# Two-layer trunk with convolution, latent attention and routed mixture of experts

A Trainium2 kernel in raw Bass, and a series of changes to it. Each change is traced through the code, then its result is given.

The kernel runs a two-layer trunk on 1024 tokens of width 1024: a gated 31-tap convolution layer, a latent-attention layer, and after each a 16-expert mixture whose rows are sorted by expert into 128-row blocks in `sorted_rows`. Each engine has its own program. TensorE does the matmuls and transposes into the eight banks of `ps`, ScalarE the table functions, many PSUM copies and the expert-row DMAs, VectorE the elementwise work, GpSimd the roots and the indirect DMAs, and the sync engine the weight loads. Order between engines comes only from hand-written semaphores, with counts built mostly from the channel block `c`, the token tile `i` or the expert block `b`. In the expert loop one block passes through gate, up, `hid`, `hidT`, down, `y_sb` and a store back to `sorted_rows`, and the limits of each expert's blocks are read from `starts` at run time.

## The inputs

The reference program's inputs, by name, type and shape:

~~~text
x: float32 [1, 1024, 1024]
c: float32 [1, 1024]
positions: int32 [1, 1024]
ada_w: float32 [2, 1024, 6144]
ada_b: float32 [2, 6144]
norm1_g: float32 [2, 1024]
norm2_g: float32 [2, 1024]
conv_w_in: float32 [1, 1024, 2048]
conv_b_in: float32 [1, 2048]
conv_w_dw: float32 [1, 31, 1024]
conv_b_dw: float32 [1, 1024]
conv_ln_g: float32 [1, 1024]
conv_ln_b: float32 [1, 1024]
conv_w_out: float32 [1, 1024, 1024]
kv_in_g: float32 [1024]
w_dkv: float32 [1024, 320]
kv_norm_g: float32 [256]
w_ukv: float32 [256, 2048]
w_dq: float32 [1, 1024, 384]
q_norm_g: float32 [1, 384]
w_uq: float32 [1, 384, 1536]
w_o: float32 [1, 1024, 1024]
router_w: float32 [1024, 16]
router_b: float32 [16]
exp_w_gate: float32 [2, 16, 1024, 512]
exp_w_up: float32 [2, 16, 1024, 512]
exp_w_down: float32 [2, 16, 512, 1024]
final_g: float32 [1024]
~~~

## The kernel

This version passes the check below. Parts that the changes do not touch are left out, as marked.

~~~python
from contextlib import ExitStack
import concourse.bass as bass
import numpy as np
from concourse import mybir
F32 = mybir.dt.float32
I32 = mybir.dt.int32
ALU = mybir.AluOpType
ACT = mybir.ActivationFunctionType
AX_X = mybir.AxisListType.X
P = 128
D = 1024
S = 1024
KD = D // P
NT = S // P
HALF = 512
TAPS = 31
PAD = TAPS - 1
NH = 8
NOPE = 128
ROPE = 64
QR = 384
KVR = 256
NE = 16
NG = 4
EPG = NE // NG
DE = 512
EPS = 1e-6
NEG = -1e30
ATTN_SCALE = 1.0 / float(np.sqrt(NOPE + ROPE))
MAX_BLOCKS = 2 * S // P + NE
ROW_BLOCKS = MAX_BLOCKS + 2
VEC_ROWS = [("c", 8), ("norm1_g", 16), ("norm2_g", 16), ("kv_in_g", 8), ("conv_b_in", 16), ("conv_b_dw", 8),
            ("conv_ln_g", 8), ("conv_ln_b", 8), ("kv_norm_g", 2), ("q_norm_g", 3)]
COL = {}
# ... lines 35 to 38 left out
NVEC = _at
COL_ADA_B = 96
COL_DW = 192
DW_ROWS = TAPS * KD // 2
COL_POS = COL_DW + 2 * DW_ROWS
NCOL = COL_POS + NT
ADA_Q = 4
ADA_CHUNKS = 2 * 6 * ADA_Q
ADA_FIRST = 2 * ADA_Q
ADA_PER_C = (ADA_CHUNKS - ADA_FIRST) // KD
ADA_SLOTS = 5
TWO_PI = 2 * np.pi
C1 = 6.28125
C2 = float(np.float32(np.float16(TWO_PI - C1)))
C3 = float(TWO_PI - C1 - C2)
ROUND = 1.5 * 2.0 ** 23
def build_trunk(nc, a, out):
    sorted_rows = nc.dram_tensor("sorted_rows", (ROW_BLOCKS * P, D), F32, kind="Internal").ap()
    x_mid = nc.dram_tensor("x_mid", (S, D), F32, kind="Internal").ap()
    with ExitStack() as ctx:
        def sb(name, *shape, dt=F32):
            return ctx.enter_context(nc.sbuf_tensor(name, [P, *shape], dt))
        def sem(name):
            return ctx.enter_context(nc.semaphore(name))
        def sems(name, n):
            return [sem(f"{name}{i}") for i in range(n)]
        ident = sb("ident", P)
# ... lines 66 to 93 left out
        ps = ctx.enter_context(nc.psum_tensor("ps", [P, 8, HALF], F32))
        base = -(-nc.sbuf_base // 64) * 64
        room = (nc.sbuf_usable_end - base) // 4
        def at(name, offset, *shape, dt=F32):
            assert offset + int(np.prod(shape)) <= room, (name, offset, shape, room)
            return nc.alloc_sbuf_tensor_at(name, [P, *shape], dt, offset=base + 4 * offset)
# ... lines 100 to 151 left out
        probsT = [xflat[:, 2048 + S * u:2048 + S * (u + 1)].rearrange("p (a b) -> p a b", b=P) for u in range(2)]
        consts_ok, vec_in, vec_T, vec_ok, c_ok = sem("consts_ok"), sem("vec_in"), sem("vec_T"), sem("vec_ok"), sem("c_ok")
        x_in = sems("x_in", 2)
        misc_in, zero_ok, zeroed = sem("misc_in"), sem("zero_ok"), sem("zeroed")
        ada_in, ada_used = sems("ada_in", ADA_SLOTS), sem("ada_used")
        mod_first, mod_ok = sem("mod_first"), sem("mod_ok")
        win_in, wout_in = sems("win_in", 2), sem("wout_in")
        pool_own, dve_own = sem("pool_own"), sem("dve_own")
        ssq_ok, rstd_ok, xn_ok = sem("ssq_ok"), sem("rstd_ok"), sem("xn_ok")
        in_T, hT_ok = sem("in_T"), sem("hT_ok")
        uv_ready, sig_ok, uv_free, tap_done = sem("uv_ready"), sem("sig_ok"), sem("uv_free"), sem("tap_done")
        conv_T, conv_ev = sem("conv_T"), sem("conv_ev")
        ln_ok, ln_rstd, vn_ok, vn_T, vT_ok, mix_ok, mixed = (sem("ln_ok"), sem("ln_rstd"), sem("vn_ok"), sem("vn_T"), sem("vT_ok"),
                                                             sem("mix_ok"), sem("mixed"))
        diag_ok, row_ps, row_ok = sem("diag_ok"), sem("row_ps"), sem("row_ok")
        ang_ok, trig_ok = sem("ang_ok"), sem("trig_ok")
        weights_in = [sems(f"{w}_in", 2) for w in ("w_gate", "w_up", "w_down")]
# ... lines 169 to 171 left out
                def s(n):
                    return sem(f"{n}_l{l}")
# ... lines 174 to 179 left out
                self.gate, self.up, self.silu = s("m_gate"), s("m_up"), s("m_silu")
                self.hid, self.hid_T, self.hidT, self.down = s("m_hid"), s("m_hid_T"), s("m_hidT"), s("m_down")
                self.y, self.y_out, self.all_out = s("m_y"), s("m_y_out"), s("m_all_out")
                self.got, self.got_base = rows_got, l * 16 * NT // 2
                self.half, self.x = s("m_half"), s("m_x")
        layers = [Layer(0), Layer(1)]
        mid_out, mid_in, out_done = sem("mid_out"), sems("mid_in", 2), sems("out_done", 2)
        aw_in = sems("aw_in", 6)
        folded = sem("folded")
        a_xn, a_T1, a_xnT, a_qin, a_M, a_ss, a_r, a_nrm, a_T2, a_ev2, a_R, a_qr, a_T3, a_ev3 = (
            sem(f"a_{n}") for n in ("xn", "T1", "xnT", "qin", "M", "ss", "r", "nrm", "T2", "ev2", "R", "qr", "T3", "ev3"))
        k_ps, k_ev, v_ps, v_ev, q_ps, q_ev = (sem(n) for n in ("k_ps", "k_ev", "v_ps", "v_ev", "q_ps", "q_ev"))
        s_ok, nb_ok, p_ok, pT_ps, pT_a, pT_v, o_ps, o_ok, o_T, oT_a, oT_v, m_ps, m_ev = (
            sem(n) for n in ("s_ok", "nb_ok", "p_ok", "pT_ps", "pT_a", "pT_v", "o_ps", "o_ok", "o_T", "oT_a", "oT_v", "m_ps", "m_ev"))
        f_r, f_ok = sem("f_r"), sem("f_ok")
        UNITS = [(i, h) for i in range(NT) for h in range(NH)]
        WO_ORDER = [4, 5, 6, 7, 0, 1, 2, 3]
        def col(name, k, n=1):
            return cols[:, COL[name] + k:COL[name] + k + n]
        def mod(l, comp, k, n=1):
            at0 = l * 48 + comp * 8 + k
            return modc[:, at0:at0 + n]
        def banks(b):
            return ps[:, b:b + 2, :].rearrange("p b c -> p (b c)")
        def ada_src(g):
            l, q = divmod(g, 6 * ADA_Q)
            return a["ada_w"][l].rearrange("(k p) n -> p k n", p=P)[:, :, q * 256:(q + 1) * 256].rearrange(
                "p k (t n) -> p k t n", n=P)
# ... lines 208 to 210 left out
        def _(sp):
# ... lines 212 to 222 left out
            for i in range(NT):
                sp.dma_start(xr[:, i, :], xsrc[i]).then_inc(x_in[i // 4], 16)
            def load_ada(g):
                if g >= ADA_SLOTS:
                    sp.wait_ge(ada_used, g - ADA_SLOTS + 1)
                sp.dma_start(ada_w[g % ADA_SLOTS][:], ada_src(g)).then_inc(ada_in[g % ADA_SLOTS], 16)
# ... lines 229 to 233 left out
            for c in range(KD):
                if c >= 2:
                    sp.wait_ge(uv_ready, 2 * (c - 1))
                for g in range(2):
                    sp.dma_start(w_in[c % 2][:, :, g, :], w_in_src[c][:, :, g, :]).then_inc(win_in[c % 2], 16)
                for g in range(ADA_FIRST + ADA_PER_C * c, ADA_FIRST + ADA_PER_C * (c + 1)):
                    load_ada(g)
            sp.wait_ge(ada_used, ADA_CHUNKS)
            sp.dma_start(w_out[:], a["conv_w_out"][0].rearrange("(k p) d -> p k d", p=P)).then_inc(wout_in, 16)
            def load_expert(m, e, u):
                l = m.l
                for n, (name, dst) in enumerate((("exp_w_gate", w_gate), ("exp_w_up", w_up), ("exp_w_down", w_down))):
                    src = a[name][l].rearrange("e (k p) n -> e p k n", p=P)[e]
                    sp.dma_start(dst[u][:], src).then_inc(m.w_in[n][u], 16)
            def load_experts(m):
                sp.wait_ge(m.plan, 1)
                with sp.Fori(1, NE // 2) as e2:
                    for u in range(2):
                        behind = sp.value_load(starts[0:1, bass.ds(2 * e2 + (u - 1), 1)], min_val=1, max_val=MAX_BLOCKS)
                        l = m.l
                        for n, (name, dst) in enumerate((("exp_w_gate", w_gate), ("exp_w_up", w_up), ("exp_w_down", w_down))):
                            sp.wait_ge((m.gate, m.up, m.down)[n], behind)
                            src = a[name][l].rearrange("e (k p) n -> e p k n", p=P)
                            src = src[bass.ds(2 * e2 + u, 1)].rearrange("e p k n -> p (e k) n")
                            sp.dma_start(dst[u][:], src).then_inc(m.w_in[n][u], 16)
            m = layers[0]
            sp.wait_ge(uv_ready, 2 * KD)
            load_expert(m, 0, 0)
            sp.wait_ge(mixed, NT)
            load_expert(m, 1, 1)
            load_experts(m)
            for i in range(NT):
                sp.wait_ge(m.x, i + 1)
                sp.dma_start(x_mid[i * P:(i + 1) * P, :], xr[:, i, :]).then_inc(mid_out, 16)
            sp.dma_start(w_dkv[:], a["w_dkv"].rearrange("(k p) n -> p k n", p=P)).then_inc(aw_in[0], 16)
            sp.dma_start(w_dq[:], a["w_dq"][0].rearrange("(k p) n -> p k n", p=P)).then_inc(aw_in[1], 16)
# ... lines 270 to 276 left out
            m = layers[1]
            sp.wait_ge(mid_out, 16 * NT)
            sp.wait_ge(a_xn, NT)
            for n, i in enumerate(WO_ORDER):
                if n == 4:
                    sp.wait_ge(o_ps, len(UNITS))
                sp.dma_start(xr[:, i, :], x_mid[i * P:(i + 1) * P, :]).then_inc(mid_in[n // 4], 16)
            load_expert(m, 0, 0)
            sp.wait_ge(m_ps, 2 * NT)
            load_expert(m, 1, 1)
            load_experts(m)
            sp.wait_ge(m.scattered, 16 * 2 * NT)
            sp.wait_ge(m.all_out, 1)
            sp.dma_start(final_row[:], a["final_g"].partition_broadcast(P)).then_inc(misc_in, 16)
            dst = out[0].rearrange("(t p) d -> t p d", p=P)
            for i in range(NT):
                sp.wait_ge(f_ok, i + 1)
                sp.dma_start(dst[i], fin[i % 2][:]).then_inc(out_done[i % 2], 16)
            for u in range(2):
                sp.wait_ge(out_done[u], 16 * NT // 2)
        @block.gpsimd
        def _(pool):
            own = Count(pool, pool_own)
            for t, v in ((ident, 0.0), (before, 1.0), (ones, 1.0), (causal, 0.0), (neghalf, -0.5)):
                own.chain(nc.gpsimd.memset(t[:], v))
            nc.gpsimd.affine_select(out=ident[:], in_=ident[:], compare_op=ALU.not_equal, fill=1.0, base=0,
# ... lines 303 to 307 left out
            nc.gpsimd.memset(zero[:], 0.0).then_inc(zero_ok, 1)
            def root(dst, src, scale, done):
                own.chain(nc.gpsimd.tensor_scalar(dst, src, scale, EPS, ALU.mult, ALU.add))
                nc.gpsimd.tensor_tensor(dst, dst, neghalf[:, 0:dst.shape[1]], ALU.pow).then_inc(done, 1)
            pool.wait_ge(ssq_ok, NT)
            root(rstd[:], ssq[:], 1.0 / D, rstd_ok)
            pool.wait_ge(zero_ok, 1)
            pool.wait_ge(hT_ok, 2 * KD)
            pool.dma_start(sorted_rows.rearrange("a b -> (a b)").rearrange("(p r n) -> p r n", p=P, n=HALF),
                           zero[:].unsqueeze(1).to_broadcast([P, 2 * ROW_BLOCKS, HALF])).then_inc(zeroed, 16)
            pool.wait_ge(ln_ok, NT)
            root(rstd[:], mv[:, :, 1], 1.0, ln_rstd)
            def moe(m):
                pool.wait_ge(ssq_ok, NT * (2 + 2 * m.l))
                root(rstd[:], ssq[:], 1.0 / D, rstd_ok)
                pool.wait_ge(m.plan, 1)
                pool.wait_ge(zeroed, 16)
                for i in range(NT):
                    for d in (d_lo, d_hi):
                        pool.indirect_dma_start(sorted_rows, bass.IndirectOffsetOnAxis(ap=d[:, i:i + 1], axis=0), xn8[:, i, :],
                                                None).then_inc(m.scattered, 16)
                pool.wait_ge(m.all_out, 1)
                for i in range(NT):
                    for n, d in enumerate((d_lo, d_hi)):
                        buf = 2 * (i % 2) + n
                        if i >= 2:
                            pool.wait_ge(m.x, i - 1)
                        pool.indirect_dma_start(got[buf][:], None, sorted_rows, bass.IndirectOffsetOnAxis(ap=d[:, i:i + 1], axis=0)
                                                ).then_inc(m.got[buf], 16)
            moe(layers[0])
            pool.wait_ge(ssq_ok, NT * 3)
            root(rstd[:], ssq[:], 1.0 / D, rstd_ok)
            pool.wait_ge(aw_in[0], 16)
            for k in range(KD):
                nc.gpsimd.tensor_scalar(w_dkv[:, k, :], w_dkv[:, k, :], col("kv_in_g", k), None, ALU.mult).then_inc(folded, 1)
            def fold(src, name, k, dst, n_in):
                pool.wait_ge(src, n_in)
                nc.gpsimd.tensor_scalar(dst, dst, col(name, k), None, ALU.mult).then_inc(folded, 1)
            def q_input(i):
                pool.wait_ge(a_xnT, i + 1)
                if i >= 2:
                    pool.wait_ge(a_M, i - 1)
                for k in range(KD):
                    nc.gpsimd.tensor_scalar(qinT[i % 2][:, k, :], xnT[i % 2][:, k, :], gainc[:, 2, k:k + 1], mod(1, 0, k), ALU.mult,
                                            ALU.add).then_inc(a_qin, 1)
            def q_roots(i):
                pool.wait_ge(a_ss, i + 1)
                own.chain(nc.gpsimd.tensor_scalar(sm[:, 16:17], sm[:, 0:1], 1.0 / KVR, EPS, ALU.mult, ALU.add))
                own.chain(nc.gpsimd.tensor_scalar(sm[:, 17:18], sm[:, 1:2], 1.0 / QR, EPS, ALU.mult, ALU.add))
                nc.gpsimd.tensor_tensor(sm[:, 18:20], sm[:, 16:18], neghalf[:, 0:2], ALU.pow).then_inc(a_r, 1)
            q_input(0)
            for k in range(QR // P):
# ... lines 360 to 368 left out
            moe(layers[1])
            pool.wait_ge(ssq_ok, 5 * NT)
            root(rstd[:], ssq[:], 1.0 / D, f_r)
        @block.scalar
        def _(act_e):
# ... lines 374 to 376 left out
            def squares(i):
                if squared.n:
                    act_e.wait_ge(ssq_ok, squared.n)
                squared.n += 1
                nc.scalar.activation(scratch[:], xr[:, i, :], ACT.Square, accum_out=ssq[:, i:i + 1]).then_inc(ssq_ok, 1)
            for i in range(NT):
                act_e.wait_ge(x_in[i // 4], 64)
# ... lines 384 to 393 left out
            def gates(c):
                act_e.wait_ge(uv_ready, 2 * c + 2)
                for half in range(2):
                    nc.scalar.activation(sig[:, half, :], ps[:, 2 * half + 1, :], ACT.Sigmoid,
                                         bias=cols[:, bass.ds(c + (COL["conv_b_in"] + KD), 1)]).then_inc(sig_ok, 1)
            def conv_out(c):
                for half in range(2):
                    act_e.wait_ge(conv_T, 2 * c + half + 1)
                    nc.scalar.activation(v_tok[:, 4 * half:4 * half + 4, bass.ds(c * P, P)],
                                         ps[:, 4 + half, :].rearrange("p (t n) -> p t n", n=P), ACT.Copy).then_inc(conv_ev, 1)
            gates(0)
            with act_e.Fori(0, KD // 2 - 1) as j:
# ... lines 406 to 411 left out
            def gate_rows(l):
                for r in range(2):
                    act_e.wait_ge(row_ps, 2 * l + r + 1)
                    nc.scalar.activation(gate_row[:, r, :], banks(4 + 2 * r), ACT.Copy).then_inc(row_ok, 1)
# ... lines 416 to 427 left out
            def moe(m):
                l = m.l
                for i in range(NT):
                    act_e.wait_ge(m.T, i + 1)
                    if i >= 2:
                        act_e.wait_ge(m.logit, i - 1)
                    for k in range(KD):
                        nc.scalar.activation(h2T[i % 2][:, k, :], banks(2 * (i % 2))[:, k * P:(k + 1) * P], ACT.Identity,
                                             bias=mod(l, 3, k), scale=gainc[:, 2 * l + 1, k:k + 1]).then_inc(m.h2T, 1)
                act_e.wait_ge(m.logit, NT)
                nc.scalar.activation(rt[:, 0, :], ps[:, 6, 0:P], ACT.Sigmoid).then_inc(m.score, 1)
                act_e.wait_ge(m.plan, 1)
                act_e.wait_ge(m.scattered, 16 * 2 * NT)
                def load_rows(b):
                    act_e.dma_start(rows[:], sorted_rows[bass.ds(b * P, P), :]).then_inc(m.rows_in, 16)
                def modulate():
                    for k in range(KD):
                        nc.scalar.activation(rowsT[:, k, :], banks(2)[:, k * P:(k + 1) * P], ACT.Identity, bias=mod(l, 3, k),
                                             scale=gainc[:, 2 * l + 1, k:k + 1]).then_inc(m.rowsT, 1)
                load_rows(0)
                act_e.wait_ge(m.rows_T, 1)
                modulate()
                load_rows(1)
                with act_e.Fori(0, NE) as e:
                    first = act_e.value_load(starts[0:1, bass.ds(e, 1)], min_val=0, max_val=MAX_BLOCKS)
                    last = act_e.value_load(starts[0:1, bass.ds(e + 1, 1)], min_val=1, max_val=MAX_BLOCKS)
                    with act_e.Fori(first, last) as b:
                        act_e.wait_ge(m.gate, b + 1)
                        nc.scalar.activation(act[:], ps[:, 0, :], ACT.Silu).then_inc(m.silu, 1)
                        act_e.wait_ge(m.rows_T, b + 2)
                        act_e.wait_ge(m.up, b + 1)
                        modulate()
                        load_rows(b + 2)
                        act_e.wait_ge(m.y, b + 1)
                        act_e.dma_start(sorted_rows[bass.ds(b * P, P), :], y_sb[:]).then_inc(m.y_out, 16)
                total = act_e.value_load(starts[0:1, NE:NE + 1], min_val=NE, max_val=MAX_BLOCKS)
                act_e.wait_ge(m.y_out, 16 * total)
                act_e.wait_ge(m.rows_in, 16 * total + 32)
                nc.scalar.activation(sm[:, 40:41], sm[:, 40:41], ACT.Copy).then_inc(m.all_out, 1)
                for i in range(NT):
                    act_e.wait_ge(m.x, i + 1)
                    squares(i)
            moe(layers[0])
            gate_rows(1)
            def copy_xnT(i):
                act_e.wait_ge(a_T1, i + 1)
                if i >= 2:
                    act_e.wait_ge(a_M, i - 1)
                    act_e.wait_ge(a_qin, KD * (i - 1))
                nc.scalar.activation(xnT[i % 2][:].rearrange("p k n -> p (k n)"), banks(0), ACT.Copy).then_inc(a_xnT, 1)
            def latent_squares(i):
                act_e.wait_ge(a_M, i + 1)
                if i >= 1:
                    act_e.wait_ge(a_nrm, i)
                nc.scalar.activation(scratch[:, 0:KVR], ps[:, 2, 0:KVR], ACT.Square, accum_out=sm[:, 0:1])
                nc.scalar.activation(scratch[:, KVR:KVR + QR], ps[:, 3, 0:QR], ACT.Square, accum_out=sm[:, 1:2]).then_inc(a_ss, 1)
            def copy_latT(i):
                act_e.wait_ge(a_T2, i + 1)
                tok = slice(i * P, (i + 1) * P)
                nc.scalar.activation(latT[:, :, tok], ps[:, 4, 0:KVR].rearrange("p (k n) -> p k n", n=P), ACT.Copy).then_inc(a_ev2, 1)
                nc.scalar.activation(krT[:, tok], ps[:, 4, KVR:KVR + P], ACT.Copy).then_inc(a_ev2, 1)
                nc.scalar.activation(cqT[:, :, tok], ps[:, 5, 0:QR].rearrange("p (k n) -> p k n", n=P), ACT.Copy).then_inc(a_ev2, 1)
            def copy_qrT(i):
                act_e.wait_ge(a_T3, i + 1)
                nc.scalar.activation(qrT[:, :, i * P:(i + 1) * P], ps[:, 7, :].rearrange("p (k n) -> p k n", n=P),
                                     ACT.Copy).then_inc(a_ev3, 1)
# ... lines 494 to 503 left out
            for n in range(2 * NH):
                act_e.wait_ge(k_ps, n + 1)
                h, half = divmod(n, 2)
                nc.scalar.activation(kT[:, h, half * HALF:(half + 1) * HALF], ps[:, n % 2, :], ACT.Copy).then_inc(k_ev, 1)
            for n in range(2 * NH):
                act_e.wait_ge(q_ps, n + 1)
                h, half = divmod(n, 2)
                nc.scalar.activation(qT[:, h, half * HALF:(half + 1) * HALF], ps[:, 4 + n % 2, :], ACT.Copy).then_inc(q_ev, 1)
            for u, (i, h) in enumerate(UNITS):
                n = (i + 1) * P
                act_e.wait_ge(nb_ok, u + 1)
                nc.scalar.activation(probs[u % 2][:, 0:n], banks(2 * (u % 2))[:, 0:n], ACT.Exp, bias=sm[:, 4 + u % 4:5 + u % 4],
                                     scale=ATTN_SCALE, accum_out=sm[:, 8 + u % 4:9 + u % 4]).then_inc(p_ok, 1)
                act_e.wait_ge(pT_ps, u + 1)
                n = min(n, HALF)
# ... lines 519 to 530 left out
        def _(dve):
            own = Count(dve, dve_own)
            ch = own.chain
            V = nc.vector
            dve.wait_ge(vec_in, 16 * (len(VEC_ROWS) + 4))
            ch(V.tensor_copy(pos_rows_f[0:NT, :], pos_rows[0:NT, :]))
            V.memset(glu[:, 0:PAD], 0.0).then_inc(uv_free, 2)
            dve.wait_ge(vec_T, 1)
            ch(V.tensor_copy(cols[:, 0:NVEC], ps[:, 7, 0:NVEC]))
            V.tensor_copy(cols[:, COL_ADA_B:NCOL], ps[:, 7, COL_ADA_B:NCOL]).then_inc(vec_ok, 1)
            dve.wait_ge(vec_ok, 1)
            def normalise(dst, i):
                return V.tensor_scalar(dst, xr[:, i, :], rstd[:, i:i + 1], None, ALU.mult)
            dve.wait_ge(rstd_ok, 1)
# ... lines 545 to 556 left out
            PI = float(np.nextafter(np.float32(np.pi), np.float32(0)))
# ... lines 558 to 561 left out
            PER_C = 2 * TAPS + 2
            def taps(c, u):
                n = 0
                for half in range(2):
                    dve.wait_ge(sig_ok, 2 * c + half + 1)
                    V.scalar_tensor_tensor(glu[:, PAD + half * HALF:PAD + (half + 1) * HALF], ps[:, 2 * half, :],
                                           cols[:, bass.ds(c + COL["conv_b_in"], 1)], sig[:, half, :], ALU.add,
                                           ALU.mult).then_inc(uv_free, 1)
                dve.wait_ge(uv_free, 2 * c + 4)
                for t in range(TAPS):
                    w = cols[:, bass.ds(c + (COL_DW + t * KD), 1)]
                    for half in range(2):
                        src = glu[:, t + half * HALF:t + half * HALF + HALF]
                        dst = acc[u][:, half * HALF:(half + 1) * HALF]
                        if t == 0:
                            V.tensor_scalar(dst, src, w, cols[:, bass.ds(c + COL["conv_b_dw"], 1)], ALU.mult, ALU.add).then_inc(tap_done, 1)
                        else:
                            dve.wait_ge(tap_done, 2 * TAPS * c + (2 * t + half - 1))
                            V.scalar_tensor_tensor(dst, src, w, dst, ALU.mult, ALU.add).then_inc(tap_done, 1)
                dve.wait_ge(tap_done, 2 * TAPS * c + 2 * TAPS)
            with dve.Fori(0, KD // 2) as j:
                for u in range(2):
# ... lines 584 to 586 left out
            for l in range(2):
                for r, name in enumerate(("norm1_g", "norm2_g")):
                    if l or r:
                        ch(V.scalar_tensor_tensor(gainc[:, 2 * l + r, :], mod(l, 1 + 3 * r, 0, KD), 1.0, col(name, KD * l, KD), ALU.add, ALU.mult))
            V.memset(sm[:], 0.0).then_inc(mod_ok, 1)
            def gate_rows(l):
                for r in range(2):
                    if l or r:
                        dve.wait_ge(row_ps, 2 * l + r)
                    for k in range(KD):
                        V.tensor_scalar(scratch[:, k * P:(k + 1) * P], ident[:], mod(l, 2 + 3 * r, k), None, ALU.mult).then_inc(diag_ok, 1)
            dve.wait_ge(ssq_ok, NT)
            gate_rows(0)
            for i in range(NT):
                dve.wait_ge(conv_ev, 2 * KD)
                for half in range(2):
                    V.bn_stats(bst[:, 2 * i + half, :], v_tok[:, i, half * HALF:(half + 1) * HALF]).then_inc(dve_own, 1)
                    own.n += 1
            dve.wait_ge(dve_own, own.n)
            for i in range(NT):
                V.bn_aggr(mv[:, i, :], bst[:, 2 * i:2 * i + 2, :].rearrange("p a b -> p (a b)")).then_inc(ln_ok, 1)
            dve.wait_ge(ln_ok, NT)
            dve.wait_ge(ln_rstd, 1)
            def add_mixed(i, half, bank, ready, n, done):
                sl = slice(half * HALF, (half + 1) * HALF)
                dve.wait_ge(ready, n)
                ch(V.tensor_tensor(scratch[:, sl], ps[:, bank, :], gate_row[:, 0, sl], ALU.mult))
                V.tensor_tensor(xr[:, i, sl], xr[:, i, sl], scratch[:, sl], ALU.add).then_inc(done, 1)
            dve.wait_ge(row_ok, 2)
            for i in range(NT + 1):
                if i < NT:
                    V.tensor_scalar(v_tok[:, i, :], v_tok[:, i, :], mv[:, i, 0:1], rstd[:, i:i + 1], ALU.subtract, ALU.mult).then_inc(vn_ok, 1)
                if i:
                    for half in range(2):
# ... lines 621 to 623 left out
                        ch(V.tensor_tensor(xr[:, i - 1, sl], xr[:, i - 1, sl], mix_t[:, sl], ALU.add))
                    V.memset(sm[:, 41:42], 0.0).then_inc(mixed, 1)
            def moe(m):
                l = m.l
                dve.wait_ge(rstd_ok, 2 + 2 * l)
                for i in range(NT):
                    normalise(xn8[:, i, :], i).then_inc(m.xn, 1)
                dve.wait_ge(m.score, 1)
                s, sbias, rank, cmp_, mask, sM, work, pre, tot = (rt[:, n, :] for n in range(9))
                G = NT * NG
# ... lines 634 to 661 left out
                def by_expert(v):
                    return v.rearrange("p (t e) -> p t e", e=NE)
                def per_tile(v):
                    return v.unsqueeze(2).to_broadcast([P, NT, NE])
# ... lines 666 to 697 left out
                for d, w, dest in ((hi, w_hi, d_hi), (lo, w_lo, d_lo)):
                    ch(V.tensor_tensor(by_expert(work), by_expert(pre), per_tile(d), ALU.is_equal))
                    ch(V.tensor_tensor(work, work, sM, ALU.mult))
                    ch(V.tensor_reduce(w[:], by_expert(work), AX_X, ALU.add))
                    ch(V.tensor_tensor(w[:], w[:], rw, ALU.mult))
                    ch(V.tensor_scalar(dest[:], d, -1.0, None, ALU.add))
                V.memset(sm[:, 40:41], 0.0).then_inc(m.plan, 1)
                with dve.Fori(0, NE) as e:
                    first_b = dve.value_load(starts[0:1, bass.ds(e, 1)], min_val=0, max_val=MAX_BLOCKS)
                    last_b = dve.value_load(starts[0:1, bass.ds(e + 1, 1)], min_val=1, max_val=MAX_BLOCKS)
                    with dve.Fori(first_b, last_b) as b:
                        dve.wait_ge(m.silu, b + 1)
                        dve.wait_ge(m.up, b + 1)
                        V.tensor_tensor(hid[:], act[:], ps[:, 1, :], ALU.mult).then_inc(m.hid, 1)
                        dve.wait_ge(m.hid_T, b + 1)
                        V.tensor_copy(hidT[:].rearrange("p k n -> p (k n)"), ps[:, 4, :]).then_inc(m.hidT, 1)
                        dve.wait_ge(m.down, b + 1)
                        dve.wait_ge(m.y_out, b * 16)
                        V.tensor_tensor(y_sb[:], banks(5), gate_row[:, 1, :], ALU.mult).then_inc(m.y, 1)
                for i in range(NT):
                    for n, w in enumerate((w_lo, w_hi)):
                        buf = 2 * (i % 2) + n
                        dve.wait_ge(m.got[buf], m.got_base + 16 * (i // 2 + 1))
                        op = V.scalar_tensor_tensor(xr[:, i, :], got[buf][:], w[:, i:i + 1], xr[:, i, :], ALU.mult, ALU.add)
                        if n:
# ... lines 723 to 729 left out
            def norm_tile(i):
                if i >= 2:
                    dve.wait_ge(a_T1, i - 1)
                normalise(xn_t[i % 2][:], i).then_inc(a_xn, 1)
            def rotate(dst1, dst2, x1, x2, cs, sn, t):
                ch(V.tensor_tensor(t[0], x1, cs, ALU.mult))
                ch(V.tensor_tensor(t[1], x2, sn, ALU.mult))
                ch(V.tensor_tensor(dst1, t[0], t[1], ALU.subtract))
                ch(V.tensor_tensor(t[0], x1, sn, ALU.mult))
                ch(V.tensor_tensor(t[1], x2, cs, ALU.mult))
                ch(V.tensor_tensor(dst2, t[0], t[1], ALU.add))
            def latents(i):
# ... lines 742 to 748 left out
                def both(v):
                    return v.unsqueeze(1).to_broadcast([P, 2, R2])
                t = [rope_t[:, n, 0:2, :] for n in range(2)]
                rotate(twice[:, 0], twice[:, 1], both(ps[:, 2, KVR:KVR + R2]), both(ps[:, 2, KVR + R2:KVR + ROPE]),
                       both(cosr[:, i, :]), both(sinr[:, i, :]), t)
                V.tensor_scalar(cqn[u][:].rearrange("p a b -> p (a b)"), ps[:, 3, 0:QR], sm[:, 19:20], None, ALU.mult).then_inc(a_nrm, 1)
            def rotate_q(i):
                u = i % 2
                R2 = ROPE // 2
                if i >= 2:
                    dve.wait_ge(a_T3, i - 1)
                dve.wait_ge(a_R, i + 1)
                x = ps[:, 6, :].rearrange("p (h n) -> p h n", n=ROPE)
                def heads(v):
                    return v.unsqueeze(1).to_broadcast([P, NH, R2])
                rotate(qro[u][:, :, 0:R2], qro[u][:, :, R2:], x[:, :, 0:R2], x[:, :, R2:], heads(cosr[:, i, :]), heads(sinr[:, i, :]),
                       [rope_t[:, 2 + n] for n in range(2)])
                V.memset(sm[:, 42:43], 0.0).then_inc(a_qr, 1)
            dve.wait_ge(trig_ok, 2)
            norm_tile(0)
# ... lines 769 to 780 left out
            def maxima(u):
                i, h = UNITS[u]
                n = (i + 1) * P
                s = banks(2 * (u % 2))
                dve.wait_ge(s_ok, u + 1)
                ch(V.tensor_tensor(s[:, i * P:n], s[:, i * P:n], causal[:], ALU.add))
                ch(V.tensor_reduce(sm[:, 12 + u % 2:13 + u % 2], s[:, 0:n], AX_X, ALU.max))
                V.tensor_scalar(sm[:, 4 + u % 4:5 + u % 4], sm[:, 12 + u % 2:13 + u % 2], -ATTN_SCALE, None, ALU.mult).then_inc(nb_ok, 1)
            def outputs(u):
                i, h = UNITS[u]
                dve.wait_ge(p_ok, u + 1)
                ch(V.reciprocal(sm[:, 20 + u % 2:21 + u % 2], sm[:, 8 + u % 4:9 + u % 4]))
                dve.wait_ge(o_ps, u + 1)
                V.tensor_scalar(scratch[:, h * P:(h + 1) * P], ps[:, 6 + u % 2, 0:P], sm[:, 20 + u % 2:21 + u % 2], None, ALU.mult).then_inc(o_ok, 1)
            def out_T(i):
                dve.wait_ge(o_T, i + 1)
                V.tensor_copy(qT[:, 4:8, i * P:(i + 1) * P], ps[:, 7, :].rearrange("p (k n) -> p k n", n=P)).then_inc(oT_v, 1)
# ... lines 798 to 810 left out
                    outputs(u - 2)
            out_T(NT - 1)
            for n, i in enumerate(WO_ORDER):
                for half in range(2):
                    sl = slice(half * HALF, (half + 1) * HALF)
                    dve.wait_ge(m_ps, 2 * n + half + 1)
                    dve.wait_ge(mid_in[n // 4], 64)
                    ch(V.tensor_tensor(mix_t2[:, sl], ps[:, 2 * (n % 2) + half, :], gate_row[:, 0, sl], ALU.mult))
                    V.tensor_tensor(xr[:, i, sl], xr[:, i, sl], mix_t2[:, sl], ALU.add).then_inc(m_ev, 1)
                dve.wait_ge(m_ev, 2 * n + 2)
            moe(layers[1])
            dve.wait_ge(f_r, 1)
            dve.wait_ge(misc_in, 64)
            for i in range(NT):
                if i >= 2:
                    dve.wait_ge(out_done[i % 2], 16 * (i // 2))
                V.scalar_tensor_tensor(fin[i % 2][:], xr[:, i, :], rstd[:, i:i + 1], final_row[:], ALU.mult, ALU.mult).then_inc(f_ok, 1)
        @block.tensor
        def _(pe):
            def T(dst, src, n=P):
                return nc.tensor.transpose(dst, src, ident[0:n, 0:n])
            def mm(dst, w, x, first, last):
                return nc.tensor.matmul(dst, w, x, start=first, stop=last)
            pe.wait_ge(consts_ok, 3)
# ... lines 835 to 840 left out
            T(ps[:, 7, COL_POS:COL_POS + NT], pos_rows_f[0:NT, :], NT).then_inc(vec_T, 1)
            def ada(slot, n_in, dst):
                pe.wait_ge(ada_in[slot], n_in)
                for t in range(2):
                    for k in range(KD):
                        last = mm(dst(t), ada_w[slot][:, k, t, :], c_col[:, k:k + 1], k == 0, k == KD - 1)
                last.then_inc(ada_used, 1)
# ... lines 848 to 859 left out
            def conv_in(c, u):
                pe.wait_ge(win_in[u], (c - u) * 16 + 32)
                for half in range(2):
                    pe.wait_ge(uv_free, 2 * c + half + 1)
                    for g in range(2):
                        for k in range(KD):
                            last = mm(ps[:, 2 * half + g, :], w_in[u][:, k, g, :], hT[:, k, half * HALF:(half + 1) * HALF],
                                      k == 0, k == KD - 1)
                    last.then_inc(uv_ready, 1)
                for n in range(ADA_PER_C):
                    g = ADA_FIRST + n
                    ada(g % ADA_SLOTS, c * 16 + 16 * (g // ADA_SLOTS + 1),
                        lambda t: ps[:, 7, bass.ds(c * (2 * ADA_PER_C) + (2 * n + t), 1)])
            def conv_T_tile(c, u):
                pe.wait_ge(tap_done, 2 * TAPS * c + 2 * TAPS)
                pe.wait_ge(conv_ev, 2 * c)
                for half in range(2):
                    for t in range(4):
                        last = T(ps[:, 4 + half, t * P:(t + 1) * P], acc[u][:, (4 * half + t) * P:(4 * half + t + 1) * P])
                    last.then_inc(conv_T, 1)
            conv_in(0, 0)
            with pe.Fori(0, KD // 2 - 1) as j:
# ... lines 882 to 887 left out
            def gate_rows(l):
                for r in range(2):
                    for k in range(KD):
                        pe.wait_ge(diag_ok, KD * (2 * l + r) + k + 1)
                        last = mm(ps[:, 4 + 2 * r + k // 4, (k % 4) * P:(k % 4 + 1) * P], ones[:], scratch[:, k * P:(k + 1) * P], True, True)
                    last.then_inc(row_ps, 1)
            pe.wait_ge(mod_ok, 1)
            pe.wait_ge(conv_ev, 2 * KD)
            gate_rows(0)
            pe.wait_ge(row_ok, 2)
            pe.wait_ge(wout_in, 16)
            for i in range(NT + 1):
                if i < NT:
                    pe.wait_ge(vn_ok, i + 1)
# ... lines 902 to 915 left out
            def moe(m):
                def T_in(i):
                    pe.wait_ge(m.xn, i + 1)
                    if i >= 2:
                        pe.wait_ge(m.h2T, KD * (i - 1))
                    for k in range(KD):
                        last = T(banks(2 * (i % 2))[:, k * P:(k + 1) * P], xn8[:, i, k * P:(k + 1) * P])
                    last.then_inc(m.T, 1)
                T_in(0)
                for i in range(NT):
                    if i + 1 < NT:
                        T_in(i + 1)
                    pe.wait_ge(m.h2T, KD * (i + 1))
                    for k in range(KD):
                        last = mm(ps[:, 6, i * NE:(i + 1) * NE], h2T[i % 2][:, k, :], router[:, k, :], k == 0, k == KD - 1)
                    last.then_inc(m.logit, 1)
                pe.wait_ge(m.mask, 1)
                mm(ps[:, 7, 0:P], before[:], rt[:, 4, :], True, True)
                mm(ps[:, 7, P:2 * P], ones[:], rt[:, 4, :], True, True).then_inc(m.rank, 1)
                def rows_T(b):
                    pe.wait_ge(m.rows_in, b * 16 + 16)
                    for k in range(KD):
                        last = T(banks(2)[:, k * P:(k + 1) * P], rows[:, k * P:(k + 1) * P])
                    last.then_inc(m.rows_T, 1)
                pe.wait_ge(m.plan, 1)
                rows_T(0)
                with pe.Fori(0, NE // 2) as e2:
                    for u in range(2):
                        first = pe.value_load(starts[0:1, bass.ds(2 * e2 + u, 1)], min_val=0, max_val=MAX_BLOCKS)
                        end = pe.value_load(starts[0:1, bass.ds(2 * e2 + (u + 1), 1)], min_val=1, max_val=MAX_BLOCKS)
                        with pe.Fori(first, end) as b:
                            pe.wait_ge(m.w_in[0][u], e2 * 16 + (m.w_base + 16))
                            pe.wait_ge(m.rowsT, b * KD + KD)
                            for k in range(KD):
                                last = mm(ps[:, 0, :], rowsT[:, k, :], w_gate[u][:, k, :], k == 0, k == KD - 1)
                            last.then_inc(m.gate, 1)
                            pe.wait_ge(m.w_in[1][u], e2 * 16 + (m.w_base + 16))
                            for k in range(KD):
                                last = mm(ps[:, 1, :], rowsT[:, k, :], w_up[u][:, k, :], k == 0, k == KD - 1)
                            last.then_inc(m.up, 1)
                            rows_T(b + 1)
                            pe.wait_ge(m.hid, b + 1)
                            for k in range(DE // P):
                                last = T(ps[:, 4, k * P:(k + 1) * P], hid[:, k * P:(k + 1) * P])
                            last.then_inc(m.hid_T, 1)
                            pe.wait_ge(m.w_in[2][u], e2 * 16 + (m.w_base + 16))
                            pe.wait_ge(m.hidT, b + 1)
                            pe.wait_ge(m.y, b)
                            for half in range(2):
                                for k in range(DE // P):
                                    last = mm(ps[:, 5 + half, :], hidT[:, k, :], w_down[u][:, k, half * HALF:(half + 1) * HALF],
                                              k == 0, k == DE // P - 1)
                            last.then_inc(m.down, 1)
            moe(layers[0])
            gate_rows(1)
            pe.wait_ge(row_ok, 4)
            def T1(i):
                pe.wait_ge(a_xn, i + 1)
                if i:
                    pe.wait_ge(a_xnT, i)
                for k in range(KD):
                    last = T(banks(0)[:, k * P:(k + 1) * P], xn_t[i % 2][:, k * P:(k + 1) * P])
                last.then_inc(a_T1, 1)
# ... lines 979 to 988 left out
            def T2(i):
                pe.wait_ge(a_nrm, i + 1)
                for k in range(3):
                    T(ps[:, 4, k * P:(k + 1) * P], lat[i % 2][:, k, :])
                for k in range(3):
                    last = T(ps[:, 5, k * P:(k + 1) * P], cqn[i % 2][:, k, :])
                last.then_inc(a_T2, 1)
            def rope_q(i):
                pe.wait_ge(a_ev2, 3 * (i + 1))
                if i:
                    pe.wait_ge(a_qr, i)
                for k in range(QR // P):
                    last = mm(ps[:, 6, :], cqT[:, k, i * P:(i + 1) * P], w_uqr[:, k].rearrange("p h n -> p (h n)"), k == 0, k == QR // P - 1)
                last.then_inc(a_R, 1)
            def T3(i):
                pe.wait_ge(a_qr, i + 1)
                if i:
                    pe.wait_ge(a_ev3, i)
                x = qro[i % 2][:].rearrange("p h n -> p (h n)")
                for k in range(NH // 2):
                    last = T(ps[:, 7, k * P:(k + 1) * P], x[:, k * P:(k + 1) * P])
                last.then_inc(a_T3, 1)
# ... lines 1011 to 1075 left out
            def out_T(i):
                pe.wait_ge(o_ok, NH * (i + 1))
                for k in range(NH):
                    last = T(ps[:, 6 + k // 4, (k % 4) * P:(k % 4 + 1) * P], scratch[:, k * P:(k + 1) * P])
                last.then_inc(o_T, 1)
# ... lines 1081 to 1118 left out
    def __init__(self, engine, own):
        self.engine, self.own, self.n = engine, own, 0
    def chain(self, instruction):
        self.n += 1
        instruction.then_inc(self.own, 1)
        self.engine.wait_ge(self.own, self.n)
INPUTS = ["x", "c", "positions", "ada_w", "ada_b", "norm1_g", "norm2_g", "conv_w_in", "conv_b_in", "conv_w_dw", "conv_b_dw",
          "conv_ln_g", "conv_ln_b", "conv_w_out", "kv_in_g", "w_dkv", "kv_norm_g", "w_ukv", "w_dq", "q_norm_g", "w_uq", "w_o",
          "router_w", "router_b", "exp_w_gate", "exp_w_up", "exp_w_down", "final_g"]
def kernel(**inputs):
# ... lines 1129 to 1133 left out
    aps = {n[3:]: nc.dram_tensor(n, v.shape, mybir.dt.from_np(v.dtype), kind="ExternalInput").ap() for n, v in arrays.items()}
    out = nc.dram_tensor("out", (1, S, D), F32, kind="ExternalOutput").ap()
# ... lines 1136 to 1139 left out
~~~

## The check

Each version is built for the chip and then run in the instruction-level simulator with its race detector on. The run must end, and the outputs must be finite and agree with the reference within bounds. A version can fail by a data race (a PSUM bank conflict among them), a semaphore race, a deadlock, NaN or inf, wrong values, a read of memory that it has not written, or a refusal by the build. The simulator fills memory that was never written with NaN and refuses most reads of bytes that still belong to an earlier tile.

## Change 1, to the kernel above

~~~diff
--- before.py
+++ after.py
@@ -458,10 +458,10 @@
                         act_e.wait_ge(m.up, b + 1)
                         modulate()
                         load_rows(b + 2)
-                        act_e.wait_ge(m.y, b + 1)
+                        act_e.wait_ge(m.y, b + 2)
                         act_e.dma_start(sorted_rows[bass.ds(b * P, P), :], y_sb[:]).then_inc(m.y_out, 16)
                 total = act_e.value_load(starts[0:1, NE:NE + 1], min_val=NE, max_val=MAX_BLOCKS)
-                act_e.wait_ge(m.y_out, 16 * total)
+                act_e.wait_ge(m.y_out, 16 * total + 16)
                 act_e.wait_ge(m.rows_in, 16 * total + 32)
                 nc.scalar.activation(sm[:, 40:41], sm[:, 40:41], ACT.Copy).then_inc(m.all_out, 1)
                 for i in range(NT):
@@ -535,6 +535,7 @@
             dve.wait_ge(vec_in, 16 * (len(VEC_ROWS) + 4))
             ch(V.tensor_copy(pos_rows_f[0:NT, :], pos_rows[0:NT, :]))
             V.memset(glu[:, 0:PAD], 0.0).then_inc(uv_free, 2)
+            V.memset(sm[:, 43:44], 0.0).then_inc(conv_ev, 2)
             dve.wait_ge(vec_T, 1)
             ch(V.tensor_copy(cols[:, 0:NVEC], ps[:, 7, 0:NVEC]))
             V.tensor_copy(cols[:, COL_ADA_B:NCOL], ps[:, 7, COL_ADA_B:NCOL]).then_inc(vec_ok, 1)
@@ -598,7 +599,7 @@
             dve.wait_ge(ssq_ok, NT)
             gate_rows(0)
             for i in range(NT):
-                dve.wait_ge(conv_ev, 2 * KD)
+                dve.wait_ge(conv_ev, 2 * KD + 2)
                 for half in range(2):
                     V.bn_stats(bst[:, 2 * i + half, :], v_tok[:, i, half * HALF:(half + 1) * HALF]).then_inc(dve_own, 1)
                     own.n += 1
@@ -702,6 +703,8 @@
                     ch(V.tensor_tensor(w[:], w[:], rw, ALU.mult))
                     ch(V.tensor_scalar(dest[:], d, -1.0, None, ALU.add))
                 V.memset(sm[:, 40:41], 0.0).then_inc(m.plan, 1)
+                V.memset(sm[:, 44:45], 0.0).then_inc(m.y, 1)
+                V.memset(sm[:, 45:46], 0.0).then_inc(m.y_out, 16)
                 with dve.Fori(0, NE) as e:
                     first_b = dve.value_load(starts[0:1, bass.ds(e, 1)], min_val=0, max_val=MAX_BLOCKS)
                     last_b = dve.value_load(starts[0:1, bass.ds(e + 1, 1)], min_val=1, max_val=MAX_BLOCKS)
@@ -712,7 +715,7 @@
                         dve.wait_ge(m.hid_T, b + 1)
                         V.tensor_copy(hidT[:].rearrange("p k n -> p (k n)"), ps[:, 4, :]).then_inc(m.hidT, 1)
                         dve.wait_ge(m.down, b + 1)
-                        dve.wait_ge(m.y_out, b * 16)
+                        dve.wait_ge(m.y_out, b * 16 + 16)
                         V.tensor_tensor(y_sb[:], banks(5), gate_row[:, 1, :], ALU.mult).then_inc(m.y, 1)
                 for i in range(NT):
                     for n, w in enumerate((w_lo, w_hi)):
@@ -872,7 +875,7 @@
                         lambda t: ps[:, 7, bass.ds(c * (2 * ADA_PER_C) + (2 * n + t), 1)])
             def conv_T_tile(c, u):
                 pe.wait_ge(tap_done, 2 * TAPS * c + 2 * TAPS)
-                pe.wait_ge(conv_ev, 2 * c)
+                pe.wait_ge(conv_ev, 2 * c + 2)
                 for half in range(2):
                     for t in range(4):
                         last = T(ps[:, 4 + half, t * P:(t + 1) * P], acc[u][:, (4 * half + t) * P:(4 * half + t + 1) * P])
@@ -892,7 +895,7 @@
                         last = mm(ps[:, 4 + 2 * r + k // 4, (k % 4) * P:(k % 4 + 1) * P], ones[:], scratch[:, k * P:(k + 1) * P], True, True)
                     last.then_inc(row_ps, 1)
             pe.wait_ge(mod_ok, 1)
-            pe.wait_ge(conv_ev, 2 * KD)
+            pe.wait_ge(conv_ev, 2 * KD + 2)
             gate_rows(0)
             pe.wait_ge(row_ok, 2)
             pe.wait_ge(wout_in, 16)
@@ -960,7 +963,7 @@
                             last.then_inc(m.hid_T, 1)
                             pe.wait_ge(m.w_in[2][u], e2 * 16 + (m.w_base + 16))
                             pe.wait_ge(m.hidT, b + 1)
-                            pe.wait_ge(m.y, b)
+                            pe.wait_ge(m.y, b + 1)
                             for half in range(2):
                                 for k in range(DE // P):
                                     last = mm(ps[:, 5 + half, :], hidT[:, k, :], w_down[u][:, k, half * HALF:(half + 1) * HALF],
~~~

The change has VectorE memsets raise `conv_ev` by 2, `m.y` by 1 and `m.y_out` by 16 in advance, and raises the printed waits on them by the same amounts. Two things are to be checked: whether every wait on `conv_ev` and `m.y` stands for the same event as before, and whether `m.y_out`, raised by both a memset and DMAs, still shows that earlier `y_sb` stores have landed.

`conv_ev` receives 2 from the memset and 2 from each `conv_out`, 18 in all. `conv_T_tile` waits for `2 * c + 2`. `conv_out(c)` adds nothing until this same call raises `conv_T`, so at most 2 + 2c can have arrived, and the wait needs both copies of every earlier block. The two waits for `2 * KD + 2` need all 18. `m.y` receives 1 from the memset and 1 per block. TensorE's `b + 1` needs blocks 0 to b - 1, because product b stands behind `m.down`, raised after that wait. The store's `b + 2` needs product b, because product b + 1 waits for store b.

`m.y_out` receives 16 from the memset and 16 per store. Before VectorE rewrites `y_sb` for block b, stores 0 to b - 1 are the only ones issued, since store b waits for product b. Their sum, 16 + 16b, equals `b * 16 + 16`, so no partial DMA count can pass the wait. `16 * total + 16` is likewise the complete sum, so every store has landed before `m.all_out` rises.

Verdict: it passes the check.

Result: the version passed the check.

## Change 2, to the kernel above

~~~diff
--- before.py
+++ after.py
@@ -53,7 +53,8 @@
 C3 = float(TWO_PI - C1 - C2)
 ROUND = 1.5 * 2.0 ** 23
 def build_trunk(nc, a, out):
-    sorted_rows = nc.dram_tensor("sorted_rows", (ROW_BLOCKS * P, D), F32, kind="Internal").ap()
+    rows_in = nc.dram_tensor("rows_in", (ROW_BLOCKS * P, D), F32, kind="Internal").ap()
+    rows_out = nc.dram_tensor("rows_out", (ROW_BLOCKS * P, D), F32, kind="Internal").ap()
     x_mid = nc.dram_tensor("x_mid", (S, D), F32, kind="Internal").ap()
     with ExitStack() as ctx:
         def sb(name, *shape, dt=F32):
@@ -183,7 +184,7 @@
                 self.got, self.got_base = rows_got, l * 16 * NT // 2
                 self.half, self.x = s("m_half"), s("m_x")
         layers = [Layer(0), Layer(1)]
-        mid_out, mid_in, out_done = sem("mid_out"), sems("mid_in", 2), sems("out_done", 2)
+        mid_out, mid_in, out_done = sem("mid_out"), sem("mid_in"), sem("out_done")
         aw_in = sems("aw_in", 6)
         folded = sem("folded")
         a_xn, a_T1, a_xnT, a_qin, a_M, a_ss, a_r, a_nrm, a_T2, a_ev2, a_R, a_qr, a_T3, a_ev3 = (
@@ -280,7 +281,7 @@
             for n, i in enumerate(WO_ORDER):
                 if n == 4:
                     sp.wait_ge(o_ps, len(UNITS))
-                sp.dma_start(xr[:, i, :], x_mid[i * P:(i + 1) * P, :]).then_inc(mid_in[n // 4], 16)
+                sp.dma_start(xr[:, i, :], x_mid[i * P:(i + 1) * P, :]).then_inc(mid_in, 16)
             load_expert(m, 0, 0)
             sp.wait_ge(m_ps, 2 * NT)
             load_expert(m, 1, 1)
@@ -291,9 +292,8 @@
             dst = out[0].rearrange("(t p) d -> t p d", p=P)
             for i in range(NT):
                 sp.wait_ge(f_ok, i + 1)
-                sp.dma_start(dst[i], fin[i % 2][:]).then_inc(out_done[i % 2], 16)
-            for u in range(2):
-                sp.wait_ge(out_done[u], 16 * NT // 2)
+                sp.dma_start(dst[i], fin[i % 2][:]).then_inc(out_done, 16)
+            sp.wait_ge(out_done, 16 * NT)
         @block.gpsimd
         def _(pool):
             own = Count(pool, pool_own)
@@ -313,7 +313,7 @@
             root(rstd[:], ssq[:], 1.0 / D, rstd_ok)
             pool.wait_ge(zero_ok, 1)
             pool.wait_ge(hT_ok, 2 * KD)
-            pool.dma_start(sorted_rows.rearrange("a b -> (a b)").rearrange("(p r n) -> p r n", p=P, n=HALF),
+            pool.dma_start(rows_in.rearrange("a b -> (a b)").rearrange("(p r n) -> p r n", p=P, n=HALF),
                            zero[:].unsqueeze(1).to_broadcast([P, 2 * ROW_BLOCKS, HALF])).then_inc(zeroed, 16)
             pool.wait_ge(ln_ok, NT)
             root(rstd[:], mv[:, :, 1], 1.0, ln_rstd)
@@ -324,7 +324,7 @@
                 pool.wait_ge(zeroed, 16)
                 for i in range(NT):
                     for d in (d_lo, d_hi):
-                        pool.indirect_dma_start(sorted_rows, bass.IndirectOffsetOnAxis(ap=d[:, i:i + 1], axis=0), xn8[:, i, :],
+                        pool.indirect_dma_start(rows_in, bass.IndirectOffsetOnAxis(ap=d[:, i:i + 1], axis=0), xn8[:, i, :],
                                                 None).then_inc(m.scattered, 16)
                 pool.wait_ge(m.all_out, 1)
                 for i in range(NT):
@@ -332,7 +332,7 @@
                         buf = 2 * (i % 2) + n
                         if i >= 2:
                             pool.wait_ge(m.x, i - 1)
-                        pool.indirect_dma_start(got[buf][:], None, sorted_rows, bass.IndirectOffsetOnAxis(ap=d[:, i:i + 1], axis=0)
+                        pool.indirect_dma_start(got[buf][:], None, rows_out, bass.IndirectOffsetOnAxis(ap=d[:, i:i + 1], axis=0)
                                                 ).then_inc(m.got[buf], 16)
             moe(layers[0])
             pool.wait_ge(ssq_ok, NT * 3)
@@ -439,7 +439,7 @@
                 act_e.wait_ge(m.plan, 1)
                 act_e.wait_ge(m.scattered, 16 * 2 * NT)
                 def load_rows(b):
-                    act_e.dma_start(rows[:], sorted_rows[bass.ds(b * P, P), :]).then_inc(m.rows_in, 16)
+                    act_e.dma_start(rows[:], rows_in[bass.ds(b * P, P), :]).then_inc(m.rows_in, 16)
                 def modulate():
                     for k in range(KD):
                         nc.scalar.activation(rowsT[:, k, :], banks(2)[:, k * P:(k + 1) * P], ACT.Identity, bias=mod(l, 3, k),
@@ -459,7 +459,7 @@
                         modulate()
                         load_rows(b + 2)
                         act_e.wait_ge(m.y, b + 1)
-                        act_e.dma_start(sorted_rows[bass.ds(b * P, P), :], y_sb[:]).then_inc(m.y_out, 16)
+                        act_e.dma_start(rows_out[bass.ds(b * P, P), :], y_sb[:]).then_inc(m.y_out, 16)
                 total = act_e.value_load(starts[0:1, NE:NE + 1], min_val=NE, max_val=MAX_BLOCKS)
                 act_e.wait_ge(m.y_out, 16 * total)
                 act_e.wait_ge(m.rows_in, 16 * total + 32)
@@ -814,7 +814,7 @@
                 for half in range(2):
                     sl = slice(half * HALF, (half + 1) * HALF)
                     dve.wait_ge(m_ps, 2 * n + half + 1)
-                    dve.wait_ge(mid_in[n // 4], 64)
+                    dve.wait_ge(mid_in, 16 * NT if n >= 4 else 64)
                     ch(V.tensor_tensor(mix_t2[:, sl], ps[:, 2 * (n % 2) + half, :], gate_row[:, 0, sl], ALU.mult))
                     V.tensor_tensor(xr[:, i, sl], xr[:, i, sl], mix_t2[:, sl], ALU.add).then_inc(m_ev, 1)
                 dve.wait_ge(m_ev, 2 * n + 2)
@@ -823,7 +823,7 @@
             dve.wait_ge(misc_in, 64)
             for i in range(NT):
                 if i >= 2:
-                    dve.wait_ge(out_done[i % 2], 16 * (i // 2))
+                    dve.wait_ge(out_done, 16 * (i - 1))
                 V.scalar_tensor_tensor(fin[i % 2][:], xr[:, i, :], rstd[:, i:i + 1], final_row[:], ALU.mult, ALU.mult).then_inc(f_ok, 1)
         @block.tensor
         def _(pe):
~~~

The change splits `sorted_rows` into `rows_in` and `rows_out`, and replaces the semaphore pairs `mid_in` and `out_done` with one semaphore each. Two things are to be checked: whether `mid_in` at 64 shows that the first four tiles of `WO_ORDER` have landed in `xr`, and whether `out_done` at `16 * (i - 1)` shows that the store from `fin[i % 2]` has finished.

The sync engine loads eight tiles of `xr` in `WO_ORDER`, each adding 16 to the one `mid_in`. Its only pause is `sp.wait_ge(o_ps, len(UNITS))` at n = 4, which counts attention outputs and no load. All eight loads can be in flight when VectorE waits for 64 at n = 0. The Trainium skill's page "DMA: Bandwidth & Descriptors" states that each of up to 16 DMA engines adds its own part of a transfer's 16, and that completion is not first-in first-out per issuing engine. A count of 64 can then hold increments from tiles 0 to 3 while a part of tiles 4 to 7 is missing. The wait does not name the first four loads, and the add into `xr[:, i, sl]` may read a tile that has not landed.

`out_done` has the same form. At i = 2 VectorE waits for 16 while stores 0 and 1 may both be in flight, so 8 and 8 would pass and `fin[0]` would be overwritten during its store. This second fault lies at the final norm, after the attention adds, so `mid_in` is met first.

Verdict: it fails with a semaphore race.

Result: the version failed with a semaphore race.

~~~text
SemaphoreRace: DVE (I-4653) waits for semaphore $205 mid_in >= 64, which can be met by SP (I-363) (incremented it to 16), SP (I-364) (incremented it to 32), SP (I-365) (incremented it to 48), SP (I-366) (incremented it to 64) and also by SP (I-368) (incremented it to 80), SP (I-369) (incremented it to 96), SP (I-370) (incremented it to 112), SP (I-371) (incremented it to 128): on hardware the wait may pass after either.
~~~

## Change 3, on top of change 1

~~~diff
--- before.py
+++ after.py
@@ -599,7 +599,7 @@
             dve.wait_ge(ssq_ok, NT)
             gate_rows(0)
             for i in range(NT):
-                dve.wait_ge(conv_ev, 2 * KD + 2)
+                dve.wait_ge(conv_ev, 2 * KD)
                 for half in range(2):
                     V.bn_stats(bst[:, 2 * i + half, :], v_tok[:, i, half * HALF:(half + 1) * HALF]).then_inc(dve_own, 1)
                     own.n += 1
~~~

The change lowers the VectorE wait on `conv_ev` before `bn_stats` from `2 * KD + 2` to `2 * KD`, while the early memset still adds 2. Two things are to be checked: whether the last `conv_out` writes to `v_tok` are complete when `bn_stats` reads them, and whether VectorE's `row_ps` wait in `gate_rows(0)` places it behind TensorE's wait on `conv_ev`.

In the version it starts from, `conv_ev` ends at 18: 2 from the memset of `sm[:, 43:44]` and 16 from `conv_out`, two halves for each of the KD = 8 blocks. The lowered wait asks for 16, which the memset and 14 copies supply. `bn_stats` reads columns from all eight blocks of `v_tok`, so this wait alone leaves the two copies of block 7 uncovered.

VectorE runs `gate_rows(0)` before that loop. At r = 0 it waits on nothing and raises `diag_ok` eight times; at r = 1 `dve.wait_ge(row_ps, 2 * l + r)` asks for 1. TensorE raises `row_ps` to 1 with the last matmul of r = 0 in its own `gate_rows(0)`, and that call stands after `pe.wait_ge(conv_ev, 2 * KD + 2)`. 18 is the complete sum, so all 16 copies are finished before those matmuls start. VectorE passes `row_ps` only afterwards, and `bn_stats` follows in its program. Inside `gate_rows(0)` TensorE's r = 0 matmuls wait only for the eight `diag_ok` that VectorE raises ahead of its `row_ps` wait, so no circle forms.

Verdict: it passes the check.

Result: the version passed the check.

## Change 4, on top of change 1

~~~diff
--- before.py
+++ after.py
@@ -963,7 +963,7 @@
                             last.then_inc(m.hid_T, 1)
                             pe.wait_ge(m.w_in[2][u], e2 * 16 + (m.w_base + 16))
                             pe.wait_ge(m.hidT, b + 1)
-                            pe.wait_ge(m.y, b + 1)
+                            pe.wait_ge(m.y, b)
                             for half in range(2):
                                 for k in range(DE // P):
                                     last = mm(ps[:, 5 + half, :], hidT[:, k, :], w_down[u][:, k, half * HALF:(half + 1) * HALF],
~~~

The change lowers TensorE's wait on `m.y` before the down-projection matmuls from `b + 1` to `b`, while the memset that raises `m.y` by 1 stays. Two things are to be checked: whether `banks(5)` of block `b - 1` has been read into `y_sb` before those matmuls overwrite it, and whether the wait on `m.hidT` at `b + 1` orders them after that read.

TensorE's down matmuls write `ps[:, 5 + half, :]`, and VectorE's product into `y_sb` reads `banks(5)` and raises `m.y`. The memset contributes 1, so a wait for `b` now shows the products of blocks 0 to b - 2 only. At b = 0 there is no earlier block to protect. From b = 1 on, the read of block b - 1 must be covered by another line.

Before those matmuls TensorE passes `pe.wait_ge(m.hid, b + 1)` and `pe.wait_ge(m.hidT, b + 1)`. VectorE computes `hid` of block b only after `dve.wait_ge(m.silu, b + 1)`. ScalarE's Silu of block b follows, in ScalarE's program, its pass through block b - 1, where `act_e.wait_ge(m.y, b + 2)` has the value b + 1. That count is the memset's 1 plus the products of blocks 0 to b - 1, and product b cannot supply any of it, since it needs `m.down` at b + 1. The read of `banks(5)` for block b - 1 is therefore complete before `m.hidT` reaches b + 1 and the overwrite begins.

Verdict: it passes the check.

Result: the version passed the check.
